# A change to a kernel

A Trainium2 kernel in raw Bass. Each change is traced through the code before it is run; then its result is given, and at the end why.

## The inputs

From the reference program:

~~~python
D_MODEL = 1024
BATCH = 1
SEQ = 256
DEPTH = 1
D_RNN = D_MODEL
N_RNN_BLOCKS = 8
RNN_BLOCK = D_RNN // N_RNN_BLOCKS
RNN_CONV_W = 4
LRU_C = 8.0
D_CONF = D_MODEL
CONF_CONV_W = 31
N_GROUPS = 4
EXPERTS_PER_GROUP = 8
N_EXPERTS = N_GROUPS * EXPERTS_PER_GROUP
TOP_K_IN_GROUP = 2
D_EXPERT = 256
RMS_EPS = 1e-6
LN_EPS = 1e-5
SPLITS = (D_RNN, 2 * D_RNN, 2 * D_RNN + D_CONF, 2 * D_RNN + 2 * D_CONF,
          2 * D_RNN + 2 * D_CONF + D_MODEL)
D_IN_PROJ = 2 * D_RNN + 2 * D_CONF + 2 * D_MODEL
kernel_name = "hawk_conformer_hmoe_block"
_drawn_inputs = setup_inputs
def setup_inputs(seed: int = 0) -> dict:
    key = jax.random.key(seed)
    ks = jax.random.split(key, 24)
    f32 = jnp.float32
    L = DEPTH
    def nrm(k, shape, scale):
        return jax.random.normal(k, shape, f32) * scale
    a0 = jax.random.uniform(ks[6], (L, D_RNN), f32, 0.9, 0.999)
    return {
        "x": jax.random.normal(ks[0], (BATCH, SEQ, D_MODEL), f32),
        "g_mix": 1.0 + nrm(ks[1], (L, D_MODEL), 0.01),
        "w_in": nrm(ks[2], (L, D_MODEL, D_IN_PROJ), D_MODEL ** -0.5),
        "rnn_conv_w": nrm(ks[3], (L, RNN_CONV_W, D_RNN), RNN_CONV_W ** -0.5),
        "rnn_conv_b": nrm(ks[4], (L, D_RNN), 0.01),
        "lru_w_r": nrm(ks[5], (L, N_RNN_BLOCKS, RNN_BLOCK, RNN_BLOCK), RNN_BLOCK ** -0.5),
        "lru_b_r": nrm(ks[7], (L, N_RNN_BLOCKS, RNN_BLOCK), 0.01),
        "lru_w_i": nrm(ks[8], (L, N_RNN_BLOCKS, RNN_BLOCK, RNN_BLOCK), RNN_BLOCK ** -0.5),
        "lru_b_i": nrm(ks[9], (L, N_RNN_BLOCKS, RNN_BLOCK), 0.01),
        "lru_a_param": jnp.log(a0) - jnp.log1p(-a0),
        "w_rnn_out": nrm(ks[10], (L, D_RNN, D_MODEL), D_RNN ** -0.5),
        "conf_conv_w": nrm(ks[11], (L, CONF_CONV_W, D_CONF), CONF_CONV_W ** -0.5),
        "conf_conv_b": nrm(ks[12], (L, D_CONF), 0.01),
        "conf_ln_g": 1.0 + nrm(ks[13], (L, D_CONF), 0.01),
        "conf_ln_b": nrm(ks[14], (L, D_CONF), 0.01),
        "w_conf_out": nrm(ks[15], (L, D_CONF, D_MODEL), D_CONF ** -0.5),
        "w_out": nrm(ks[16], (L, D_MODEL, D_MODEL), D_MODEL ** -0.5),
        "g_ffn": 1.0 + nrm(ks[17], (L, D_MODEL), 0.01),
        "w_group_router": nrm(ks[18], (L, D_MODEL, N_GROUPS), D_MODEL ** -0.5),
        "b_group_router": nrm(ks[19], (L, N_GROUPS), 0.01),
        "w_expert_router": nrm(ks[20], (L, D_MODEL, N_EXPERTS), D_MODEL ** -0.5),
        "b_expert_router": nrm(ks[21], (L, N_EXPERTS), 0.01),
        "w_gate": nrm(ks[22], (L, N_EXPERTS, D_MODEL, D_EXPERT), D_MODEL ** -0.5),
        "w_up": nrm(ks[23], (L, N_EXPERTS, D_MODEL, D_EXPERT), D_MODEL ** -0.5),
        "w_down": nrm(jax.random.fold_in(key, 99), (L, N_EXPERTS, D_EXPERT, D_MODEL), D_EXPERT ** -0.5),
        "g_final": 1.0 + nrm(jax.random.fold_in(key, 100), (D_MODEL,), 0.01),
    }
def setup_inputs(seed=0):
    import zlib
    import numpy as np
    out = dict(_drawn_inputs(seed))
    spreads = {}
    factors = {'g_mix': 12.03,
     'rnn_conv_b': 8.801,
     'lru_b_r': 36.98,
     'lru_b_i': 29.551,
     'conf_ln_g': 200.0,
     'conf_ln_b': 200.0,
     'b_group_router': 21.568,
     'b_expert_router': 64.0,
     'g_final': 181.31,
     'conf_conv_b': 8.0,
     'g_ffn': 8.0}
    for name, (base, spread) in spreads.items():
        noise = np.random.default_rng([zlib.crc32(name.encode()), seed]).standard_normal(out[name].shape)
        drawn = base * np.exp(spread * noise) if base else spread * noise
        out[name] = __import__('jax').numpy.asarray(drawn.astype(out[name].dtype))
    for name, factor in factors.items():
        out[name] = (out[name] * factor).astype(out[name].dtype)
    return out
~~~

## The kernel

This version passes the check below. Parts that the changes do not touch are left out, as marked.

~~~python
import itertools
from contextlib import ExitStack
import concourse.bass as bass
from concourse import mybir
F32 = mybir.dt.float32
F32R = mybir.dt.float32r
BF16 = mybir.dt.bfloat16
I32 = mybir.dt.int32
ALU = mybir.AluOpType
ACT = mybir.ActivationFunctionType
ENG = mybir.EngineType
AX = mybir.AxisListType.X
P = 128
T = 256
TC = T // P
D = 1024
KC = D // P
CONVW = 31
# ... lines 19 to 22 left out
NG = 4
NE = 32
PER_GROUP = NE // NG
FE = 256
FC = FE // P
SLOTS = 64
QUAD = 4
PANEL = 2048
# ... lines 31 to 52 stand in the diff
FIXED_UNITS = FIXED // QUAD * QUAD_UNITS
SPAN_UNITS = NE // QUAD // SPANS * QUAD_UNITS
def rows_quad(quad):
# ... lines 56 to 81 stand in the diff
R_GMIX, R_RCB, R_RCW, R_BR, R_BI, R_A, R_CCB, R_LNG, R_LNB, R_GFFN, R_CCW = 0, 1, 2, 6, 7, 8, 9, 10, 11, 12, 13
NROW = R_CCW + CONVW
def bcast(ap, axis, n):
    shape = list(ap.shape)
    shape[axis] = n
    return ap.broadcast_to(shape)
def build(nc, x, g_mix, w_in, rnn_conv_w, rnn_conv_b, lru_w_r, lru_b_r, lru_w_i, lru_b_i, lru_a_param,
          w_rnn_out, conf_conv_w, conf_conv_b, conf_ln_g, conf_ln_b, w_conf_out, w_out, g_ffn,
          w_group_router, b_group_router, w_expert_router, b_expert_router, w_gate, w_up, w_down,
          g_final, out):
    stack = ExitStack()
    mixer_mem = ExitStack()
    def sb(name, shape, dt=F32, where=None):
        return (where or stack).enter_context(nc.sbuf_tensor(name, shape, dt))
# ... lines 96 to 101 left out
    def sem(name):
        return stack.enter_context(nc.semaphore(name))
    with stack:
        ps = stack.enter_context(nc.psum_tensor("ps", [P, 8, 512], F32))
        with ExitStack() as alias:
            ring = sb("ring", [P, 2 * LOW, PANEL], F32, alias)
        ring_r = sb("ring_r", [P, 2 * LOW, PANEL], F32R)
        with ExitStack() as alias:
            hres = sb("hres", [P, TC, D], F32, alias)
            actT = sb("actT", [P, KC, T], F32, alias)
        extra = sb("extra", [P, 2, PANEL])
# ... lines 113 to 119 stand in the diff
        ones_b = sb("ones_b", [P, P], BF16)
# ... lines 121 to 134 stand in the diff
        capacity = sb("capacity", [P, MAX_ROUNDS - 1])
        selT = sb("selT", [P, 2, T], F32R)
        wslot = sb("wslot", [P, 2])
        ssp = sb("ssp", [P, TC, SEG])
        u_hi = sb("u_hi", [P, KC, T], F32R, mixer_mem)
        u_lo = sb("u_lo", [P, KC, T], F32R, mixer_mem)
        MIXER = [("bufB", 0), ("bufG", 0), ("cpad", CONVW - 1), ("bufC", 0), ("bufD", 0), ("gateB", 0),
                 ("bufA", RNNW - 1), ("gateA", 0)]
        with ExitStack() as alias:
            bufB, bufG, cpad, bufC, bufD, gateB, bufA, gateA = (
                sb(name, [P, KC, T + pad], F32, alias) for name, pad in MIXER)
        _, bufG_r, cpad_r, bufC_r, _, _, bufA_r, gateA_r = (
            sb(name + "_r", [P, KC, T + pad], F32R, mixer_mem) for name, pad in MIXER)
        vecs = bufB[0:NROW, 0:4, :].rearrange("p a b -> p (a b)")
        gmix = bufD[0:KC, 0, 0:P]
        diag = bufG[:, 0, :]
# ... lines 151 to 169 stand in the diff
            mask = sb("mask", [P, TC, NE], BF16, alias)
        y_hi = sb("y_hi", [P, D], F32R, moe_mem)
        y_lo = sb("y_lo", [P, D], F32R, moe_mem)
        sel = sb("sel", [P, TC, QUAD * SLOTS], F32R, moe_mem)
        sgate = sb("sgate", [P, FE], F32, moe_mem)
        with ExitStack() as alias:
# ... lines 176 to 182 stand in the diff
        router_in = sem("router_in")
        gffn_in = sem("gffn_in")
        gfin_in = sem("gfin_in")
        mixw_full = [sem(f"mixw_full{i}") for i in range(SEG)]
        ex_full = [sem(f"ex_full{i}") for i in range(RING)]
# ... lines 188 to 245 left out
        act_hT = sem("act_hT")
        dve_gw = sem("dve_gw")
        pe_logit = sem("pe_logit")
# ... lines 249 to 256 stand in the diff
        dve_mask = sem("dve_mask")
        dve_rank = sem("dve_rank")
        pe_rankT = sem("pe_rankT")
        dve_comb = sem("dve_comb")
# ... lines 261 to 268 left out
        pe_gather = sem("pe_gather")
        act_xslot = sem("act_xslot")
# ... lines 271 to 308 left out
        group_ps = ps[:, 7, T + TC * (NG + NE):T + TC * (NG + NE) + TC * NG].rearrange("p (t g) -> p t g", t=TC)
# ... lines 310 to 314 left out
            return ps[:, m % LRU_BANKS, 0:T]
        def gate_acc(i, j):
            return ps[:, 4 + i % 2, j * T:(j + 1) * T]
# ... lines 318 to 332 stand in the diff
        def pairs_done(b):
            return block_experts(b)[0] // 2 if b < BLOCKS else PAIRS
        def slot_kn(t, s):
            return t[:, s, :].rearrange("p (k n) -> p k n", k=KC)
        param_rows = [(R_GMIX, g_mix), (R_CCW, conf_conv_w[0]), (R_RCW, rnn_conv_w[0]), (R_RCB, rnn_conv_b),
                      (R_CCB, conf_conv_b), (R_GFFN, g_ffn),
                      (R_BR, lru_b_r.rearrange("l h j -> l (h j)")),
# ... lines 340 to 371 stand in the diff
                else:
                    sp.wait_ge(pe_down, pair + (2 if part == DOWN_ROWS else second + 1))
            def placed(at):
                return nc.values_load(order_e[0:1, bass.ds(at, 1)], engines=[ENG.SP], min_val=0, max_val=NE - 1)
            order = [(seg, p) for p in range(SEG) for seg in (SEG_CVAL, SEG_CGATE)]
            order += [(seg, p) for seg in (SEG_RNN, SEG_GELU, SEG_GA, SEG_GB, 6, 7, 8) for p in range(SEG)]
            for k in range(NMIX):
                if k >= SEG:
                    sp.wait_ge(pe_chunk, KC + 2 * (k - SEG + 1))
                seg, p = order[k]
                if seg < 6:
                    src = win_v[:, :, seg * D + p * PN: seg * D + (p + 1) * PN]
                else:
                    src = tail_v[seg - 6][:, :, p * PN:(p + 1) * PN]
# ... lines 386 to 390 left out
                else:
                    sp.dma_start(slot_kn(ring, MIX_SLOT + k % SEG), src).then_inc(mixw_full[k % SEG], 16)
                if k == HALVED - 1:
                    for r, v in param_parts:
                        sp.dma_start(vecs[r:r + v.shape[0], :], v).then_inc(vec_in, 16)
                if k == 5:
                    for w, v in enumerate((lru_w_r, lru_w_i)):
                        sp.dma_start(lruw[:, w, :, :], v[0].rearrange("h i j -> i h j")).then_inc(lruw_in, 16)
                if k == K_GB:
                    sp.dma_start(wrt[:, :, 0:NG], rows_by_chunk(w_group_router[0])).then_inc(router_in, 16)
# ... lines 401 to 424 stand in the diff
                experts = unit_places(n) if n < FIXED_UNITS else [placed(e) for e in unit_places(n)]
                place_free(0, n)
                load_unit(n, experts=experts)
            sp.wait_ge(rounds_ready, 1)
            n_rounds = nc.values_load(rounds[0:1, 0:1], engines=[ENG.SP], min_val=1, max_val=MAX_ROUNDS)
            with loop(ENG.SP, 1, n_rounds * SPANS) as i:
                for n in range(SPAN_UNITS):
                    experts = [placed(i % SPANS * (NE // SPANS) + e) for e in unit_places(n)]
                    place_free(i, n)
                    load_unit(n, experts=experts)
            sp.wait_ge(pe_gu, n_rounds * PAIRS)
            sp.dma_start(gfin, bcast(g_final.rearrange("(a d) -> a d", a=1), 0, P)).then_inc(gfin_in, 16)
            for tc in range(TC):
                for half in range(2):
                    cols = slice(half * D // 2, (half + 1) * D // 2)
                    if (tc, half) == LAST_OUT:
                        sp.wait_ge(gp_out, 1)
                    else:
                        sp.wait_ge(dve_out, 2 * tc + half + 1)
                    sp.dma_start(out_v[:, tc, cols], hres[:, tc, cols]).then_inc(out_done, 16)
            sp.wait_ge(out_done, 16 * 2 * TC)
        @block.gpsimd
        def _(gp):
            n = [0]
            def link(ins):
                n[0] += 1
                ins.then_inc(gp_step, 1)
                gp.wait_ge(gp_step, n[0])
            link(gp.memset(ident[:, :], 0.0))
            link(gp.memset(ones[:, :], 1.0))
            link(gp.affine_select(out=ident[:, :], in_=ident[:, :], compare_op=ALU.not_equal, fill=1.0, base=0,
                                  pattern=[[-1, P]], channel_multiplier=1))
            gp.memset(stat[:, 21:22], RMS_EPS).then_inc(gp_eps, 1)
            link(gp.memset(ones_b[:, :], 1.0))
            link(gp.affine_select(out=tri_b[:, :], in_=ones_b[:, :], compare_op=ALU.is_gt, fill=0.0, base=0,
                                  pattern=[[1, P]], channel_multiplier=-1))
            link(gp.memset(stat[:, 20:21], LN_EPS))
            link(gp.memset(bufA[:, :, 0:RNNW - 1], 0.0))
            link(gp.memset(cpad[:, :, 0:CONVW - 1], 0.0))
            link(gp.iota(iota_s[:, :], pattern=[[1, SLOTS]], base=1, channel_multiplier=0,
                         allow_small_or_imprecise_dtypes=True))
            link(gp.iota(desc[:, :], pattern=[[-1, NE]], base=NE, channel_multiplier=0,
                         allow_small_or_imprecise_dtypes=True))
            for kind, width in enumerate((SLOTS, SLOTS // 2)):
# ... lines 469 to 480 stand in the diff
                    link(gp.memset(place_slots[:, GROUP_PLACE[u]:GROUP_PLACE[u + 1]], float(SLOTS)))
            rank_first = 0
            for first, last in RANK_PLACES:
                link(gp.iota(place_d[:, first:last], pattern=[[-1, last - first]], base=NE - rank_first,
                             channel_multiplier=0, allow_small_or_imprecise_dtypes=True))
                rank_first += last - first
            link(gp.iota(capacity[:, :], pattern=[[SLOTS // 2, MAX_ROUNDS - 1]], base=SLOTS // 2, channel_multiplier=0,
                         allow_small_or_imprecise_dtypes=True))
            link(gp.iota(place_k[:, 0:1], pattern=[[0, 1]], base=0, channel_multiplier=1,
                         allow_small_or_imprecise_dtypes=True))
            link(gp.memset(place_k[:, 1:2], -1.0))
            link(gp.affine_select(out=place_k[:, 1:2], in_=place_k[:, 1:2], compare_op=ALU.is_ge, fill=0.0,
                                  base=-FIXED, pattern=[[0, 1]], channel_multiplier=1))
            link(gp.iota(place_k[:, 2:3], pattern=[[0, 1]], base=NE, channel_multiplier=-1,
                         allow_small_or_imprecise_dtypes=True))
            gp.affine_select(out=place_k[:, 2:3], in_=place_k[:, 2:3], compare_op=ALU.is_ge, fill=float(NE - FIXED),
                             base=FIXED, pattern=[[0, 1]], channel_multiplier=-1).then_inc(gp_place, 1)
            for k in POOL_LO:
                gp.wait_ge(act_whi, SPLIT.index(k) + 1)
                for part in range(WLO_PARTS):
                    cols = slice(part * PANEL // WLO_PARTS, (part + 1) * PANEL // WLO_PARTS)
# ... lines 502 to 513 stand in the diff
        @block.scalar
        def _(act):
            act.dma_start(gmix, g_mix.rearrange("a (c p) -> (a c) p", p=P)).then_inc(gmix_in, 16)
# ... lines 517 to 526 left out
            act.activation(stat[:, 4:6], stat[:, 0:2], ACT.Sqrt, scale=1.0 / D, bias=stat[:, 21:22]).then_inc(act_std, 1)
            act.wait_ge(dve_gmix, 1)
            for c in range(KC):
                act.wait_ge(pe_uT, c // 2 + 1)
                act.activation(actT[:, c, :], ps[:, 4 + c // 2, c % 2 * T:(c % 2 + 1) * T], ACT.Copy,
                               scale=lsc[:, 6, c:c + 1]).then_inc(act_xg, 1)
            for b in range(4):
                act.wait_ge(dve_uT, b + 1)
                act.activation(uT_pair(u_hi, b), uT_pair(u_full, b), ACT.Copy).then_inc(act_evac, 2)
# ... lines 536 to 544 left out
            def weight_hi(k):
                act.wait_ge(mixw_full[k % SEG], 16 * (k // SEG + 1))
                act.activation(ring_r[:, HI_SLOT + k % SEG, :], ring[:, MIX_SLOT + k % SEG, :], ACT.Copy
                               ).then_inc(act_whi, 1)
            def take_panel(k, func, dst, chunks=(0, 1)):
                for m in [2 * k + j for j in chunks]:
                    c = m % KC
                    act.wait_ge(pe_chunk, KC + m + 1)
                    act.activation(dst[:, c, 0:T], ps[:, m % 4, 0:T], func).then_inc(act_evac, 1)
# ... lines 554 to 655 left out
            for h, half in enumerate(C_HALVES):
                act.wait_ge(dve_lru, 4 + h)
                act.activation(bufA_r[:, half, 0:T], chunks(state)[:, half, :], ACT.Copy).then_inc(act_split, 1)
# ... lines 659 to 666 left out
            act.activation(lnw[:, 2, :], ps[:, 5, 0:T], ACT.Sqrt, scale=1.0 / D, bias=stat[:, 20:21]).then_inc(act_sq, 1)
# ... lines 668 to 670 left out
            for h, half in enumerate(C_HALVES):
                for c in C_CHUNKS[h]:
                    act.activation(bufC[:, c, :], cpad[:, c, CONVW - 1:], ACT.Silu, scale=par[:, c, R_LNG:R_LNG + 1],
                                   bias=par[:, c, R_LNB:R_LNB + 1]).then_inc(act_silu, 1)
                act.wait_ge(act_silu, (h + 1) * KC // 2)
                act.activation(cpad_r[:, half, 0:T], bufC[:, half, :], ACT.Copy).then_inc(act_split, 1)
# ... lines 677 to 679 left out
            for p in range(SEG):
                weight_hi(K_YB + 2 + p)
                for c in (2 * p, 2 * p + 1):
                    act.wait_ge(dve_yb, 2 * c + 2)
                    act.activation(bufA_r[:, c, 0:T], gateA[:, c, :], ACT.Copy).then_inc(act_split, 1)
# ... lines 685 to 694 left out
            def take_hT(p):
                for c in (2 * p, 2 * p + 1):
                    act.wait_ge(pe_hT, c + 1)
                    act.activation(actT[:, c, :], ps[:, c % 2, 0:T], ACT.Copy).then_inc(act_hT, 1)
# ... lines 699 to 705 left out
            take_hT(SEG - 1)
            act.wait_ge(dve_rstd2, 1)
            act.wait_ge(dve_hg, 2 * SEG)
# ... lines 709 to 719 stand in the diff
            act.activation(stat[:, 2:4], stat[:, 8:10], ACT.Exp).then_inc(act_rexp, 1)
            def weighted_hi(pair, downs, weights):
                act.wait_ge(pe_down, downs)
                act.wait_ge(dve_ws, weights)
                act.activation(y_hi[:, :], ps[:, 6:8, :].rearrange("p a b -> p (a b)"), ACT.Copy,
                               scale=wslot[:, pair:pair + 1]).then_inc(act_yhi, 1)
            count = count_register(ENG.Activation)
            with loop(ENG.Activation, 0, count) as r:
# ... lines 728 to 744 stand in the diff
                        if pair == 0:
                            weighted_hi(0, r * PAIRS + pairs_done(2 * u + 1), r * NE + 2 * pairs_done(2 * u + 1))
                act.wait_ge(dve_ws, (r + 1) * NE)
                for half in range(2):
                    act.wait_ge((pe_down_half, pe_down)[half], (r + 1) * PAIRS)
                    act.activation(y_hi[:, half * 512:(half + 1) * 512], ps[:, 6 + half, :], ACT.Copy,
                                   scale=wslot[:, 1:2]).then_inc(act_yhi, 1)
# ... lines 752 to 758 stand in the diff
            act.wait_ge(act_fssq, 1)
            act.activation(stat[:, 4:5], stat[:, 0:1], ACT.Sqrt, scale=1.0 / D, bias=stat[:, 21:22]).then_inc(act_fstd, 1)
            act.wait_ge(dve_fin, 1)
            act.activation(stat[:, 5:6], stat[:, 1:2], ACT.Sqrt, bias=stat[:, 21:22]).then_inc(act_fstd, 1)
            act.wait_ge(dve_fin, 3)
            act.activation(last_cols, ps[:, 3, :], ACT.Copy, scale=stat[:, 7:8]).then_inc(act_last, 1)
        @block.vector
        def _(v):
# ... lines 767 to 771 left out
            def link(ins):
                v.wait_ge(dve_step, step(ins))
            def weight_lo(k):
                v.wait_ge(act_whi, SPLIT.index(k) + 1)
                v.tensor_tensor(ring_r[:, MIX_SLOT + k % SEG, :], ring[:, MIX_SLOT + k % SEG, :],
                                ring_r[:, HI_SLOT + k % SEG, :].bitcast(F32), ALU.subtract).then_inc(dve_wlo, 1)
            def operand_lo(count, lo, full, hi):
                v.wait_ge(act_split, count - 1)
                v.tensor_tensor(lo, full, hi.bitcast(F32), ALU.subtract).then_inc(dve_split, 1)
# ... lines 781 to 801 left out
            for half, hi_sem, lo_sem in ((0, act_whi_early, dve_wlo_early), (1, act_whi, dve_wlo)):
                cols = slice(half * PANEL // 2, (half + 1) * PANEL // 2)
                v.wait_ge(hi_sem, 1)
                v.tensor_tensor(ring_r[:, MIX_SLOT + 1, cols], ring[:, MIX_SLOT + 1, cols],
                                ring_r[:, HI_SLOT + 1, cols].bitcast(F32), ALU.subtract).then_inc(lo_sem, 1)
            v.wait_ge(pe_par, 1)
            v.tensor_copy(par[:, :, :].rearrange("p k r -> p (k r)"), par_ps).then_inc(par_ready, 1)
# ... lines 809 to 881 left out
            def sum_chunks(src):
                v.tensor_reduce(lnw[:, 1, :], src.rearrange("p c t -> p t c"), AX, ALU.add).then_inc(dve_chunks, 1)
# ... lines 884 to 889 left out
            for h, half in enumerate(C_HALVES):
                cols = slice(h * D, (h + 1) * D)
# ... lines 892 to 908 left out
            v.tensor_tensor(centred, centred, bcast(lnw[:, 0:1, :], 1, KC), ALU.mult).then_inc(dve_norm, 1)
# ... lines 910 to 914 left out
            for p in range(SEG):
# ... lines 916 to 921 left out
                    operand_lo(6 + c, gateA_r[:, c, :], gateA[:, c, :], bufA_r[:, c, 0:T])
                weight_lo(K_YB + 2 + p)
            def ffn_gain(p):
# ... lines 925 to 931 stand in the diff
                for tc in range(TC):
                    v.wait_ge(pe_wout, 2 * p + tc + 1)
                    hcol = hres[:, tc, p * PN:(p + 1) * PN]
# ... lines 935 to 944 left out
            v.wait_ge(act_ssq, TC + 2 * SEG)
            link(v.tensor_reduce(stat[:, 0:2], ssp[:, :, :], AX, ALU.add))
            v.tensor_scalar(stat[:, 2:4], stat[:, 0:2], 1.0 / D, RMS_EPS, ALU.mult, ALU.add).then_inc(dve_var, 1)
# ... lines 948 to 953 left out
            for tc in range(TC):
                last = step(v.scalar_tensor_tensor(out=logit_ps[:, tc, :], in0=ps[:, 2 + tc, 0:NG + NE],
                                                   scalar=stat[:, 6 + tc:7 + tc], in1=brt[:, :],
                                                   op0=ALU.mult, op1=ALU.add))
            v.wait_ge(dve_step, last)
# ... lines 959 to 966 left out
            is_top, q_e, first, rest, rank_in, q_2 = (route_ps[:, a, :, :] for a in (0, 1, 2, 3, 4, 1))
            kept, first_in, second = (rt[:, a, :, :] for a in (4, 11, 8))
# ... lines 969 to 975 left out
            v.tensor_tensor(rt[:, 0, :, 0:NG], gl, bcast(col(12), 2, NG), ALU.subtract).then_inc(dve_route, 1)
# ... lines 977 to 1015 left out
            for tc in range(TC):
                last = step(v.scalar_tensor_tensor(out=rank_in[:, tc, :], in0=ps[:, 6, NE * tc:NE * (tc + 1)],
# ... lines 1018 to 1021 left out
            def fill_sel(u, ranks):
                first, n = group_places(u)
# ... lines 1024 to 1160 left out
        def _(pe):
# ... lines 1162 to 1283 left out
            def h_transposes(p):
                for c in (2 * p, 2 * p + 1):
                    if c >= 2:
                        pe.wait_ge(act_hT, c - 1)
                    for tc in range(TC):
                        pe.wait_ge(dve_h, 2 * p + tc + 1)
                        last = pe.transpose(ps[:, c % 2, tc * P:(tc + 1) * P], hres[:, tc, c * P:(c + 1) * P],
                                            ident[:, :])
                    last.then_inc(pe_hT, 1)
            def logits(p):
                for c in (2 * p, 2 * p + 1):
                    pe.wait_ge(act_hT, c + 1)
                    for tc in range(TC):
                        last = pe.matmul(ps[:, 2 + tc, 0:NG + NE], actT[:, c, tc * P:(tc + 1) * P], wrt[:, c, :],
# ... lines 1298 to 1318 left out
            logits(SEG - 1).then_inc(pe_logit, 1)
            pe.wait_ge(gp_step, 16)
            pe.wait_ge(gp_place, 1)
            for b in range(4):
# ... lines 1323 to 1326 left out
                last = pe.matmul(ps[:, b, :], ident[:, :], hres[:, b // 2, b % 2 * 512:(b % 2 + 1) * 512],
                                 start=True, stop=False, skip_group_check=True)
            last.then_inc(pe_h_in, 1)
# ... lines 1330 to 1339 left out
            for tc in range(TC):
                last = pe.transpose(ps[0:NE, 7, tc * P:(tc + 1) * P], rt[:, 11, tc, :], ident[:, :])
            last.then_inc(pe_rankT, 1)
            keep_warm(1)
            def place_ranks():
# ... lines 1345 to 1347 left out
                for tc in range(TC):
                    pe.matmul(ranks_ps[:, tc * NE:(tc + 1) * NE], rankT0[:, tc * P:(tc + 1) * P],
                              place[:, 2, :], start=True, stop=True)
                pe.matmul(rankT_ps, place[:, 2, :], rankT0[:, :], start=True, stop=True).then_inc(pe_place, 1)
            def scatter(pair, y, halves=(0, 1), stop=False):
                for nn in halves:
                    for tc in range(TC):
                        last = pe.matmul(ps[:, 2 * tc + nn, :], selT[:, pair, tc * P:(tc + 1) * P],
# ... lines 1356 to 1379 stand in the diff
                    b = 2 * u + pair
                    first, count = block_experts(b)
                    width = P // count
                    if pair == 1:
                        pe.wait_ge(act_hidT, g * 2 + 1)
                    seconds = range(2) if count == QUAD else (pair,)
                    at_end = u == GROUPS - 1 and pair == 1
                    if at_end:
                        pe.wait_ge(dve_selT, g + 1)
# ... lines 1389 to 1410 stand in the diff
                                         start=(tc == 0), stop=(tc == TC - 1))
                    last.then_inc(pe_ws, 1)
                    if pair == 1:
                        pe.wait_ge(dve_selT, g + 1)
                    if b:
                        scatter(1 - pair, y_hi)
                    pe.wait_ge(dve_hid, g * 2 + (pair + 1))
                    for f in range(FC):
                        last = pe.transpose(ps[:, 4, f * P:(f + 1) * P], hid[:, f * P:(f + 1) * P], ident[:, :])
                    last.then_inc(pe_hidT, 1)
                    if b:
                        scatter(1 - pair, y_lo)
# ... lines 1423 to 1444 stand in the diff
                                                 start=(f == 0), stop=(f == FC - 1), skip_group_check=True)
                            if f == FC - 1:
                                last.then_inc((pe_down_half, pe_down)[nn], count // 2)
            count = count_register(ENG.PE)
            with loop(ENG.PE, 0, count) as i:
# ... lines 1450 to 1454 left out
                for half in range(2):
                    pe.wait_ge(act_yhi, i * ROUND_COPIES + (BLOCKS + half))
                    scatter(1, y_hi, halves=(half,))
                for half in range(2):
                    pe.wait_ge(dve_ylo, i * ROUND_COPIES + (BLOCKS + half))
# ... lines 1460 to 1464 left out
def kernel(**inputs):
# ... lines 1466 to 1470 left out
    for name in _INS:
        a = np.ascontiguousarray(inputs[name])
        arrays[f"in_{name}"] = a
        args.append(nc.dram_tensor(f"in_{name}", a.shape, mybir.dt.from_np(a.dtype), kind="ExternalInput").ap())
# ... lines 1475 to 1479 left out
~~~

## The check

Each version is built for the chip and then run in the instruction-level simulator with its race detector on. The run must end, and the outputs must be finite and agree with the reference within bounds. A version can fail by a data race, a semaphore race, a deadlock, NaN or inf, wrong values, a read of memory that it has not written, or a refusal by the build. The simulator fills memory that was never written with NaN and refuses most reads of bytes that still belong to an earlier tile.

## Change 1, to the kernel above

~~~diff
--- before.py
+++ after.py
@@ -31,22 +31,21 @@
 PN = PANEL // KC
 SEG = D // PN
 NMIX = 9 * SEG
-UNITS = 6
-RING = 10
+RING = 22
 PAIRS = NE // 2
-WIDE_GROUP = (False, True, False, True, False)
+WIDE_GROUP = (False, False, True, True, False)
 WIDE_EXPERTS = QUAD * sum(WIDE_GROUP)
 NEXT = 2 * QUAD
 GROUPS = len(WIDE_GROUP)
 BLOCKS = 2 * GROUPS
 GROUP_PLACE = [0, *itertools.accumulate(QUAD if wide else 2 * QUAD for wide in WIDE_GROUP)]
 FIXED = 8
-RANK_PLACES = [(0, 8), (8, 12), (20, 24), (12, 20), (24, 32)]
+RANK_PLACES = [(0, 8), (16, 24), (8, 16), (24, 32)]
 NARROW_FIXED = slice(0, FIXED)
 ROUND_COPIES = BLOCKS + 1
 LAST_OUT = (TC - 1, 1)
 MAX_ROUNDS = T // (SLOTS // 2)
-QUAD_UNITS = 6
+QUAD_UNITS = 12
 ROWS_QUAD = 3
 GATE, UP, DOWN_ROWS, DOWN = range(4)
 SPANS = 2
@@ -56,26 +55,28 @@
     return quad % (SPAN_UNITS // QUAD_UNITS) == ROWS_QUAD
 def quad_part(n):
     quad, m = divmod(n, QUAD_UNITS)
-    return quad, (GATE, UP, DOWN_ROWS if rows_quad(quad) else DOWN)[m // 2], m % 2
+    return quad, (GATE, UP, DOWN_ROWS if rows_quad(quad) else DOWN)[m // 4], m // 2 % 2, m % 2
 def unit_places(n):
-    quad, part, second = quad_part(n)
+    quad, part, second, j = quad_part(n)
     if part == DOWN_ROWS:
-        return [QUAD * quad + j for j in range(QUAD)]
-    return [QUAD * quad + 2 * second + j for j in range(2)]
+        return [QUAD * quad + 2 * j, QUAD * quad + 2 * j + 1]
+    return [QUAD * quad + 2 * second + j]
 def landed(n):
-    return sum(16 * (4 if quad_part(m)[1] == DOWN_ROWS else 2) for m in range(n % RING, n + 1, RING))
+    return sum(16 * len(unit_places(m)) for m in range(n % RING, n + 1, RING))
 def last_in(slot):
     return slot + (SPAN_UNITS - 1 - slot) // RING * RING
 def group_places(u):
     return GROUP_PLACE[u], GROUP_PLACE[u + 1] - GROUP_PLACE[u]
 SECOND = 512.0
 LOW = 6
+HIGH = 18
+GAIN_PLACE, OUT_PLACE = RING - 2, RING - 1
 K_RNN, K_GELU, K_GA, K_GB, K_YA, K_YB, K_WOUT = (n * SEG for n in range(2, 9))
 SPLIT = list(range(1, NMIX))
 POOL_LO = list(range(2, K_YB + 1)) + [K_WOUT + 2, K_WOUT + 3]
 DVE_LO = [k for k in SPLIT if k not in POOL_LO]
 HI_SLOT, MIX_SLOT = SEG, 2 * SEG
-GFIN_SLOT = 4
+GFIN_SLOT = 8
 HALVED = 2
 LRU_BANKS = 6
 WLO_PARTS = 2
@@ -113,7 +114,6 @@
         with ExitStack() as alias:
             hidT = sb("hidT", [P, FC, P], F32, alias)
             place = sb("place", [NE, 3, NE], F32, alias)
-        par = sb("par", [P, KC, NROW])
         ident = sb("ident", [P, P])
         ones = sb("ones", [P, P])
         tri_b = sb("tri_b", [P, P], BF16)
@@ -121,14 +121,12 @@
         with ExitStack() as alias:
             rankT0 = sb("rankT0", [NE, T], F32, alias)
             order_e = sb("order_e", [1, NE], I32, alias)
-        wrt = sb("wrt", [P, KC, NG + NE])
-        brt = sb("brt", [P, NG + NE])
         stat = sb("stat", [P, 22])
         rounds = sb("rounds", [P, 1], I32)
         iota_s = sb("iota_s", [P, SLOTS])
         desc = sb("desc", [P, NE])
         slot_no = sb("slot_no", [P, 2])
-        block_row = sb("block_row", [NE, BLOCKS, P], BF16)
+        ident_b = sb("ident_b", [NE, NE], BF16)
         place_k = sb("place_k", [NE, 3])
         place_d = sb("place_d", [NE, NE])
         place_slots = sb("place_slots", [P, NE + NEXT])
@@ -151,19 +149,21 @@
         lruw = gateB[:, :, :].rearrange("p (w a) (h j) -> p w (a h) j", w=2, h=2)
         lsc = sb("lsc", [P, 8, KC], F32, mixer_mem)
         lnw = sb("lnw", [P, 3, T], F32, mixer_mem)
+        par = sb("par", [P, KC, NROW], F32, mixer_mem)
+        wrt = sb("wrt", [P, KC, NG + NE], F32, mixer_mem)
+        brt = sb("brt", [P, NG + NE], F32, mixer_mem)
         mixer_mem.close()
         moe_mem = stack
-        ring_high = sb("ring_high", [P, 2 * (RING - 1 - LOW), PANEL], F32, moe_mem)
+        ring_high = sb("ring_high", [P, HIGH - 2 * LOW, PANEL], F32, moe_mem)
         rank = sb("rank", [P, TC, NE + NEXT], F32, moe_mem)
         comb_hl = sb("comb_hl", [P, TC, NE, 2], F32R, moe_mem)
         place_c = sb("place_c", [NE, 3], F32, moe_mem)
         with ExitStack() as alias:
             gffn = sb("gffn", [P, D], F32, alias)
-        hn_hi = sb("hn_hi", [P, TC, D], F32R, moe_mem)
-        with ExitStack() as alias:
-            hg = sb("hg", [P, TC, D], F32, alias)
-        hn_lo = sb("hn_lo", [P, TC, D], F32R, moe_mem)
-        xslot = sb("xslot", [P, KC, QUAD * SLOTS], F32, moe_mem)
+        ring_gain = sb("ring_gain", [P, PANEL], F32, moe_mem)
+        hn = sb("hn", [P, TC, D], F32, moe_mem)
+        ring_out = sb("ring_out", [P, PANEL], F32, moe_mem)
+        xslot = sb("xslot", [P, KC, P], F32, moe_mem)
         with ExitStack() as alias:
             rt = sb("rt", [P, 12, TC, NE], F32, alias)
             logit = sb("logit", [P, TC, NG + NE], F32, alias)
@@ -176,7 +176,7 @@
             secondT = sb("secondT", [NE, T], F32, alias)
         hid = sb("hid", [P, FE], F32, moe_mem)
         rankT = sb("rankT", [NE, T], BF16, moe_mem)
-        gfin = ring[:, 2 * GFIN_SLOT, 0:D]
+        gfin = ring[:, GFIN_SLOT, 0:D]
         x_in = [sem(f"x_in{tc}") for tc in range(TC)]
         vec_in = sem("vec_in")
         lruw_in = sem("lruw_in")
@@ -249,8 +249,6 @@
         dve_rstd2 = sem("dve_rstd2")
         dve_hg = sem("dve_hg")
         act_scaled = sem("act_scaled")
-        act_hn = sem("act_hn")
-        gp_hn = sem("gp_hn")
         dve_route = sem("dve_route")
         act_rexp = sem("act_rexp")
         pe_rank = sem("pe_rank")
@@ -318,15 +316,22 @@
         def rnn_acc(i, j):
             return ps[:, 4 + i % 2, j * T:(j + 1) * T]
         u_full = bufC
+        GATHERS = KC // 2 + 2
+        def first_gather(c):
+            return ps[:, 4 + c % 2, 0:2 * P]
         def uT_pair(t, b):
             return t[:, 2 * b:2 * b + 2, :].rearrange("p a b -> p (a b)")
         def by_stride(row):
             return row.rearrange("p (k a) -> p a k", k=KC)
         def unit(n):
             u = n % RING
-            if u == RING - 1:
-                return extra
-            return ring[:, 2 * u:2 * u + 2, :] if u < LOW else ring_high[:, 2 * (u - LOW):2 * (u - LOW) + 2, :]
+            if u == GAIN_PLACE:
+                return ring_gain[:, :]
+            if u == OUT_PLACE:
+                return ring_out[:, :]
+            if u >= HIGH:
+                return extra[:, u - HIGH, :]
+            return ring[:, u, :] if u < 2 * LOW else ring_high[:, u - 2 * LOW, :]
         def block_experts(b):
             first, n = group_places(b // 2)
             return first + b % 2 * n // 2, n // 2
@@ -340,32 +345,31 @@
                       (R_BI, lru_b_i.rearrange("l h j -> l (h j)")), (R_A, lru_a_param),
                       (R_LNG, conf_ln_g), (R_LNB, conf_ln_b)]
         param_parts = [(r + a, v[a:min(a + 16, v.shape[0]), :]) for r, v in param_rows for a in range(0, v.shape[0], 16)]
-        last_cols = xslot[:, 4:6, :].rearrange("p a b -> p (a b)")
+        last_cols = hn[:, 1, 0:512]
         moments = logit[:, 0, 0:12].rearrange("p (h a) -> p h a", h=2)
         block = stack.enter_context(nc.Block())
         @block.sync
         def _(sp):
             for tc in range(TC):
                 sp.dma_start(hres[:, tc, :], x_v[:, tc, :]).then_inc(x_in[tc], 16)
-            def load_unit(n, quarters=range(4), experts=None):
-                _, part, second = quad_part(n)
+            def load_unit(n, experts=None):
+                _, part, second, _ = quad_part(n)
                 experts = experts or unit_places(n)
                 dst, full = unit(n), ex_full[n % RING]
-                for quarter in quarters:
-                    j = quarter // 2
-                    if part == DOWN_ROWS:
-                        src = w_down[0, bass.ds(experts[quarter], 1), :, :].rearrange("a (f p) n -> p (a f) n", p=P)
-                        sp.dma_start(dst[:, j, quarter % 2 * D:(quarter % 2 + 1) * D], src[:, second, :]).then_inc(full, 16)
-                    elif quarter % 2 == 0:
-                        src = {GATE: w_gate, UP: w_up, DOWN: w_down}[part][0, bass.ds(experts[j], 1), :, :]
-                        sp.dma_start(dst[:, j, :], src.rearrange("a (p k) n -> p (a k n)", p=P)).then_inc(full, 16)
+                if part == DOWN_ROWS:
+                    for j in range(2):
+                        src = w_down[0, bass.ds(experts[j], 1), :, :].rearrange("a (f p) n -> p (a f) n", p=P)
+                        sp.dma_start(dst[:, j * D:(j + 1) * D], src[:, second, :]).then_inc(full, 16)
+                else:
+                    src = {GATE: w_gate, UP: w_up, DOWN: w_down}[part][0, bass.ds(experts[0], 1), :, :]
+                    sp.dma_start(dst, src.rearrange("a (p k) n -> p (a k n)", p=P)).then_inc(full, 16)
             def place_free(span, n):
                 if n >= RING:
                     n -= RING
                 else:
                     n = last_in(n)
                     span -= 1
-                quad, part, second = quad_part(n)
+                quad, part, second, _ = quad_part(n)
                 pair = span * (PAIRS // SPANS) + 2 * quad
                 if part < DOWN_ROWS:
                     sp.wait_ge((pe_gu_half, pe_gu)[part], pair + second + 1)
@@ -401,24 +405,29 @@
                     sp.dma_start(wrt[:, :, NG:], rows_by_chunk(w_expert_router[0])).then_inc(router_in, 16)
                     sp.dma_start(brt[:, 0:NG], bcast(b_group_router, 0, P)).then_inc(router_in, 16)
                     sp.dma_start(brt[:, NG:], bcast(b_expert_router, 0, P)).then_inc(router_in, 16)
-                if K_RNN <= k < K_GA:
-                    load_unit((k - K_RNN) // 4, ((k - K_RNN) % 4,))
-                if K_YB - 1 <= k < K_WOUT - 1:
-                    load_unit(LOW, (k - K_YB + 1,))
+                if K_RNN <= k < K_GA and (k - K_RNN) % 2 == 0:
+                    load_unit((k - K_RNN) // 2)
+                if k in (K_YB - 1, K_YB + 1):
+                    load_unit(2 * LOW + (k - K_YB + 1) // 2)
                 if K_WOUT - 1 <= k <= K_WOUT:
                     if k == K_WOUT - 1:
                         sp.wait_ge(dve_chunks, 2)
-                    load_unit(LOW + 1, (2 * (k - K_WOUT + 1),))
+                    load_unit(2 * LOW + 2 + k - K_WOUT + 1)
             sp.wait_ge(pe_chunk, KC + 8 * KC)
             sp.wait_ge(dve_yb, 1)
             sp.dma_start(gffn[:, :], bcast(g_ffn, 0, P)).then_inc(gffn_in, 16)
-            load_unit(LOW + 2)
-            for p in (1, 3):
+            for n in (2 * LOW + 4, 2 * LOW + 5):
+                load_unit(n)
+            for p in range(SEG):
                 sp.wait_ge(pe_wout, 2 * (p + 1))
-                for s in (HI_SLOT + p, MIX_SLOT + p):
-                    load_unit(s // 2)
+                for n in (HI_SLOT + p, MIX_SLOT + p):
+                    load_unit(n)
+            load_unit(OUT_PLACE)
+            sp.wait_ge(dve_hg, 2 * SEG)
+            load_unit(GAIN_PLACE)
             sp.wait_ge(pe_h_in, 1)
-            load_unit(RING - 1)
+            for n in (HIGH, HIGH + 1):
+                load_unit(n)
             for n in range(RING, SPAN_UNITS):
                 if n == FIXED_UNITS:
                     sp.wait_ge(dve_order, 1)
@@ -469,12 +478,9 @@
                 for first in range(0, P, width):
                     link(gp.iota(slot_no[first:first + width, kind:kind + 1], pattern=[[0, 1]], base=1,
                                  channel_multiplier=1, allow_small_or_imprecise_dtypes=True))
-            link(gp.memset(block_row[:, :, :], 0.0))
-            for b in range(BLOCKS):
-                first, count = block_experts(b)
-                rows = block_row[:, b, :].rearrange("q (h s) -> q h s", h=count)
-                link(gp.affine_select(out=rows, in_=rows, compare_op=ALU.not_equal, fill=1.0, base=-first,
-                                      pattern=[[-1, count], [0, P // count]], channel_multiplier=1))
+            link(gp.memset(ident_b[:, :], 0.0))
+            link(gp.affine_select(out=ident_b[:, :], in_=ident_b[:, :], compare_op=ALU.not_equal, fill=1.0, base=0,
+                                  pattern=[[-1, NE]], channel_multiplier=1))
             link(gp.memset(place_slots[:, :], float(SLOTS // 2)))
             for u in range(GROUPS):
                 if WIDE_GROUP[u]:
@@ -502,12 +508,6 @@
                     gp.tensor_tensor(ring_r[:, MIX_SLOT + k % SEG, cols], ring[:, MIX_SLOT + k % SEG, cols],
                                      ring_r[:, HI_SLOT + k % SEG, cols].bitcast(F32), ALU.subtract
                                      ).then_inc(gp_wlo, 1)
-            for half in range(2):
-                cols = slice(half * D // 2, (half + 1) * D // 2)
-                for tc in range(TC):
-                    gp.wait_ge(act_hn, half * TC + tc + 1)
-                    gp.tensor_tensor(hn_lo[:, tc, cols], hg[:, tc, cols], hn_hi[:, tc, cols].bitcast(F32),
-                                     ALU.subtract).then_inc(gp_hn, 1)
             gp.wait_ge(gfin_in, 16)
             gp.wait_ge(act_last, 1)
             gp.tensor_tensor(hres[:, TC - 1, 512:], last_cols, gfin[:, 512:], ALU.mult).then_inc(gp_out, 1)
@@ -709,11 +709,8 @@
             for half in range(2):
                 cols = slice(half * D // 2, (half + 1) * D // 2)
                 for tc in range(TC):
-                    act.activation(hg[:, tc, cols], hg[:, tc, cols], ACT.Copy, scale=stat[:, 6 + tc:7 + tc]
+                    act.activation(hn[:, tc, cols], hn[:, tc, cols], ACT.Copy, scale=stat[:, 6 + tc:7 + tc]
                                    ).then_inc(act_scaled, 1)
-                for tc in range(TC):
-                    act.wait_ge(act_scaled, half * TC + tc + 1)
-                    act.activation(hn_hi[:, tc, cols], hg[:, tc, cols], ACT.Copy).then_inc(act_hn, 1)
             act.wait_ge(dve_route, 1)
             act.activation(rt[:, 1, :, 0:NG], rt[:, 0, :, 0:NG], ACT.Exp).then_inc(act_rexp, 1)
             act.wait_ge(dve_route, 2)
@@ -728,17 +725,25 @@
                 for u in range(GROUPS):
                     g = r * GROUPS + u
                     for c in range(KC // 2):
-                        act.wait_ge(pe_gather, g * (KC // 2) + (c + 1))
-                        act.activation(xslot[:, 2 * c:2 * c + 2, :].rearrange("p a b -> p (a b)"), ps[:, 4 + c % 2, :],
+                        act.wait_ge(pe_gather, g * GATHERS + (c + 1))
+                        act.activation(xslot[:, 2 * c:2 * c + 2, :].rearrange("p a b -> p (a b)"), first_gather(c),
                                        ACT.Copy).then_inc(act_xslot, 1)
+                    def second_slots(half):
+                        act.wait_ge(pe_gather, g * GATHERS + (KC // 2 + 1 + half))
+                        act.activation(xslot[:, KC // 2 * half:KC // 2 * (half + 1), :].rearrange("p a b -> p (a b)"),
+                                       ps[:, 7, :], ACT.Copy).then_inc(act_xslot, 1)
                     if u:
                         weighted_hi(1, r * PAIRS + pairs_done(2 * u), r * NE + 2 * pairs_done(2 * u))
                     for pair in range(2):
                         act.wait_ge(pe_gu, r * PAIRS + pairs_done(2 * u + pair + 1))
                         act.activation(sgate[:, :], ps[:, 4, 0:FE], ACT.Silu).then_inc(act_sg, 1)
+                        if pair == 0:
+                            second_slots(0)
                         act.wait_ge(pe_hidT, g * 2 + (pair + 1))
                         act.activation(hidT[:, :, :].rearrange("p a b -> p (a b)"), ps[:, 4, 0:FE], ACT.Copy
                                        ).then_inc(act_hidT, 1)
+                        if pair == 0:
+                            second_slots(1)
                         if u == 0 and pair == 0:
                             act.wait_ge(rounds_ready, 1)
                             nc.regs_mov(count, nc.values_load(rounds[0:1, 0:1], engines=[ENG.Activation], min_val=1, max_val=MAX_ROUNDS))
@@ -752,7 +757,7 @@
             n_rounds = nc.snap(count, min_val=1, max_val=MAX_ROUNDS)
             ready(ACT.Sqrt, 2)
             act.wait_ge(pe_scat, n_rounds * (2 * ROUND_COPIES))
-            act.activation(xslot[:, 0:4, :].rearrange("p a b -> p (a b)"),
+            act.activation(hn[:, 0, :],
                            ps[:, 0:2, :].rearrange("p a b -> p (a b)"), ACT.Square,
                            accum_out=stat[:, 0:1]).then_inc(act_fssq, 1)
             act.wait_ge(gp_eps, 1)
@@ -925,7 +930,7 @@
                 for tc in range(TC):
                     v.wait_ge(dve_h, 2 * p + tc + 1)
                     cols = slice(p * PN, (p + 1) * PN)
-                    v.tensor_tensor(by_stride(hg[:, tc, :])[:, cols.start // KC:cols.stop // KC, :],
+                    v.tensor_tensor(by_stride(hn[:, tc, :])[:, cols.start // KC:cols.stop // KC, :],
                                     hres[:, tc, cols].rearrange("p (a k) -> p a k", k=KC),
                                     gffn[:, cols].rearrange("p (a k) -> p a k", k=KC), ALU.mult).then_inc(dve_hg, 1)
             for p in range(SEG):
@@ -1356,24 +1361,32 @@
                                          y[:, nn * 512:(nn + 1) * 512], start=False, stop=stop,
                                          skip_group_check=True)
                 last.then_inc(pe_scat, 1)
-            pe.wait_ge(gp_hn, TC)
+            pe.wait_ge(act_scaled, TC)
             def mixture_step(i, u):
                 g = i * GROUPS + u
-                def block_unit(b, part, second):
+                def block_unit(b, part, second, j):
                     n = block_experts(b)[0] // QUAD * QUAD_UNITS
-                    n += [quad_part(n + m)[1:] for m in range(QUAD_UNITS)].index((part, second))
+                    n += [quad_part(n + m)[1:] for m in range(QUAD_UNITS)].index((part, second, j))
                     span, n = i * SPANS + n // SPAN_UNITS, n % SPAN_UNITS
                     pe.wait_ge(ex_full[n % RING], span * landed(last_in(n % RING)) + landed(n))
                     return unit(n)
+                def gather(dst, pair, c):
+                    for tc in range(TC):
+                        last = pe.matmul(dst, hn[:, tc, c * P:(c + 1) * P],
+                                         sel[:, tc, pair * P:(pair + 1) * P].bitcast(F32),
+                                         start=(tc == 0), stop=(tc == TC - 1))
+                    return last
+                def second_slots(half):
+                    for c in range(KC // 2 * half, KC // 2 * (half + 1)):
+                        last = gather(ps[:, 7, c % 4 * P:(c % 4 + 1) * P], 1, c)
+                    last.then_inc(pe_gather, 1)
                 pe.wait_ge(dve_sel, g + 1)
                 for c in range(KC):
                     if c >= 4 and c % 2 == 0:
-                        pe.wait_ge(act_xslot, g * (KC // 2) + (c // 2 - 1))
+                        pe.wait_ge(act_xslot, g * GATHERS + (c // 2 - 1))
                     if c == KC // 2:
-                        pe.wait_ge(gp_hn, 2 * TC)
-                    for t, (part, tc) in enumerate([(a, b) for a in (hn_hi, hn_lo) for b in range(TC)]):
-                        last = pe.matmul(ps[:, 4 + c // 2 % 2, c % 2 * T:(c % 2 + 1) * T], part[:, tc, c * P:(c + 1) * P],
-                                         sel[:, tc, :], start=(t == 0), stop=(t == 2 * TC - 1))
+                        pe.wait_ge(act_scaled, 2 * TC)
+                    last = gather(first_gather(c // 2)[:, c % 2 * P:(c % 2 + 1) * P], 0, c)
                     if c % 2:
                         last.then_inc(pe_gather, 1)
                 for pair in range(2):
@@ -1389,22 +1402,25 @@
                     for part in (GATE, UP):
                         if at_end:
                             keep_warm((24, 28)[part])
-                        w = [block_unit(b, part, second).rearrange("p a (k n) -> p a k n", n=FE) for second in seconds]
+                        w = []
                         for k in range(KC):
                             if pair == 0 and part == 0 and k in (0, KC - 2):
-                                pe.wait_ge(act_xslot, g * (KC // 2) + KC // 2 - (k == 0))
+                                pe.wait_ge(act_xslot, g * GATHERS + KC // 2 - (k == 0))
                             for j in range(count):
+                                if k == 0:
+                                    w.append(block_unit(b, part, seconds[j // 2], j % 2).rearrange("p (k n) -> p k n", n=FE))
                                 last = pe.matmul(ps[width * j:width * (j + 1), 4, part * FE:(part + 1) * FE],
-                                                 xslot[:, k, pair * P + j * width:pair * P + (j + 1) * width],
-                                                 w[j // 2][:, j % 2, k, :], start=(k == 0), stop=(k == KC - 1),
+                                                 xslot[:, k, j * width:(j + 1) * width],
+                                                 w[j][:, k, :], start=(k == 0), stop=(k == KC - 1),
                                                  skip_group_check=True)
                         last.then_inc((pe_gu_half, pe_gu)[part], count // 2)
                         if u == pair == part == 0:
                             place_ranks()
-                    if pair == 0:
-                        pe.wait_ge(dve_comb, 1)
                     if b:
                         pe.wait_ge(dve_ylo, i * ROUND_COPIES + b)
+                    if pair == 0:
+                        second_slots(0)
+                        pe.wait_ge(dve_comb, 1)
                     for tc in range(TC):
                         last = pe.matmul(ps[:, 6, 0:2 * count], sel[:, tc, pair * P:(pair + 1) * P],
                                          comb_hl[:, tc, first:first + count, :].rearrange("p a b -> p (a b)"),
@@ -1423,22 +1439,30 @@
                     if pair == 0:
                         pe.wait_ge(dve_rankT, 1)
                         for a in range(2):
-                            last = pe.matmul(ps[:, 5, a * T:(a + 1) * T], block_row[:, 2 * u + a, :], rankT[:, :],
-                                             start=True, stop=True)
+                            e, n = block_experts(2 * u + a)
+                            rows = bcast(ident_b[:, e:e + n].rearrange("q (e s) -> q e s", s=1), 2, P // n)
+                            last = pe.matmul(ps[:, 5, a * T:(a + 1) * T], rows, rankT[:, :], start=True, stop=True)
                         last.then_inc(pe_bc, 1)
+                        pe.wait_ge(act_xslot, g * GATHERS + (KC // 2 + 1))
+                        second_slots(1)
                     pe.wait_ge(act_hidT, g * 2 + (pair + 1))
                     pe.wait_ge(dve_ws, i * NE + 2 * pairs_done(b + 1))
                     by_pair = not rows_quad(first // QUAD)
-                    if by_pair:
-                        w = [block_unit(b, DOWN, second)[:, j, :] for second in seconds for j in range(2)]
+                    w = []
                     for f in range(FC):
                         if not by_pair:
-                            rows = block_unit(b, DOWN_ROWS, f)
-                            w = [rows[:, (first + j) % QUAD // 2, (first + j) % 2 * D:((first + j) % 2 + 1) * D]
-                                 for j in range(count)]
+                            w = []
                         at = f * D if by_pair else 0
                         for nn in range(2):
+                            if pair == f == 0 and nn == 1:
+                                pe.wait_ge(act_xslot, (g + 1) * GATHERS)
                             for j in range(count):
+                                if len(w) == j:
+                                    if by_pair:
+                                        w.append(block_unit(b, DOWN, seconds[j // 2], j % 2))
+                                    else:
+                                        e = (first + j) % QUAD
+                                        w.append(block_unit(b, DOWN_ROWS, f, e // 2)[:, e % 2 * D:(e % 2 + 1) * D])
                                 last = pe.matmul(ps[width * j:width * (j + 1), 6 + nn, :],
                                                  hidT[:, f, width * j:width * (j + 1)],
                                                  w[j][:, at + nn * 512:at + (nn + 1) * 512],
~~~

### Trace

1. Hunks in order.
- Constants: RING 22, QUAD_UNITS 12, wide groups now u=2,3, RANK_PLACES reordered, GFIN_SLOT 8.
- Unit helpers: one unit is one 2048-column panel; quad_part gains j.
- SBUF: par, wrt, brt move into mixer_mem; block_row becomes ident_b; hn_hi/hn_lo/hg become one hn; ring_gain, ring_out are new; xslot is halved.
- Semaphores act_hn, gp_hn go; GATHERS = 6.
- unit(), last_cols, load_unit, place_free and the SP preload sequence.
- Pool: ident_b is built and the low subtraction removed.
- ACT: scales hn, copies 256-column gathers, adds second_slots.
- DVE: gain writes hn.
- PE: fp32 gather, second_slots through bank 7, lazy weights, broadcast rows, a bank 7 wait.

2. Places. SEG = 4, SPAN_UNITS = 48, FIXED_UNITS = 24. GROUP_PLACE = 0,8,16,20,24,32. RANK_PLACES covers 0-8, 16-24, 8-16, 24-32, so every column of place_d is written, and the wide places 16-23 get ranks 8-15. DOWN_ROWS quads are 3 and 7, both narrow.

3. Do units name the right experts? n=0..3 are GATE (second,j) = (0,0),(0,1),(1,0),(1,1), experts 0..3. n=44..47 are quad 3 DOWN_ROWS: second 0,0,1,1 and j 0,1,0,1, experts 12+2j and 13+2j. PE asks for `block_unit(b, DOWN_ROWS, f, e // 2)` and slices `e % 2`, which matches `dst[:, j * D:(j + 1) * D]`. Wide block 4 (first 16, count 2) uses seconds=(0,), j=0,1: places 16, 17. Block 5 uses second 1: 18, 19. These agree.

4. Landing counts. Slot 0 holds 0, 22, 44: 16+16+32 = 64 per span, as `landed(last_in(0))` gives. load_unit increments 16 for a plain unit and 2 x 16 for DOWN_ROWS. The two transfers share a semaphore, but PE waits for their full sum, and the next load waits for PE's use.

5. Slot reuse. n=22 waits pe_gu_half >= 1, met by block 0's +2 after all GATE reads. n=30 takes slot 8, previously n=8 (DOWN, quad 0), and waits pe_down >= 1. In the next span n=0 waits for unit 44, quad 3 DOWN_ROWS, with pe_down pair+2 = 8. Unit 44 is already loaded and PE can consume it without later units, so there is no cycle. gfin in panel 8: the last occupant is n=30, quad 2, m=6, UP, covered by `pe_gu, n_rounds * PAIRS`.

6. Preloads. k=8,10,12,14 load panels 0..3; k=27,29 load 12,13; k=31,32 load 14,15; then 16,17. These are the panels the old quarters loaded at the same k. For p, after pe_wout 2(p+1), panels 4+p and 8+p are loaded; k=32+p uses exactly those slots and PE has finished both tc. Panels 18,19 are `extra`, over hres/actT, after pe_h_in, which follows the logits on PE.

7. Overlay in bytes from the mixer base: bufC 41920, bufD 50112, gateB 58304, bufA 66496, gateA 74784, lsc 82976, lnw 83232, par 86304, wrt 87712, brt 88864, end 89008. New MoE: ring_high 0..49152, ring_gain 49996..58188, hn ..66380, ring_out ..74572, xslot ..78668, y_hi ..82764, y_lo ..86860, sel ..88908, sgate ..89932, hid and rankT ..91468 (unpadded).

8. Does ring_out meet live data? It lies on gateB's tail and bufA. The load follows pe_wout 8, after PE's last read of bufA_r. Where ACT puts the discarded output of its act_ssq squares is in left-out lines, so that cannot be checked. ring_gain covers gffn and bufD: `sp.wait_ge(dve_hg, 2 * SEG)` is all eight gain products, so gffn is finished.

9. par, wrt, brt lie under y_lo, sel and the first bytes of sgate. DVE fills sel only after routing, which needs pe_logit, hence wrt's last read; brt is read earlier on DVE before the waited `dve_step`. par's printed readers are in the mixer. No printed read is late.

10. Space. Outside the overlay, par 1408, wrt 1152, brt 144 and block_row 2560 leave and ident_b 64 enters: -5200. The MoE end goes 87372 to 91468: +4096. Net -1104 against a version that fits. The mixer end rises 2704 against the same -5200. It fits.

11. Pool. The first sixteen links (ten, then two and four slot_no) are unchanged, so `gp_step, 16` means the same. ident_b is linked before gp_place, which PE waits for. affine_select puts 1 where p = e. rows has shape [32, n, 128/n] with step 0: 128 columns, bf16 against bf16 rankT. Each output partition takes its expert's row, as block_row gave. Partitions stay in dim 0; the Trainium skill's page on SBUF says later dims are element steps, and a zero step is one. Whether the builder takes a 3-D stationary operand is not stated.

12. Gather numerics. hn is plain fp32 and sel is bitcast to F32, so both operands are fp32; the hi/lo split is unneeded. Waits `act_scaled, TC` = 2 cover the first half of the columns for both tc, and 4 the second. Removing gp_hn leaves no printed waiter.

13. Gather handshake, g=0: c=0,1 bank 4; c=2,3 bank 5; c=4 waits act_xslot 1; c=6 waits 2. pe_gather reaches 4. GATE waits 3 at k=0 (six chunks ready), then 4 at k=6. ACT copies four times, then waits pe_gu before overwriting xslot. second_slots(0) raises pe_gather to 5, ACT copies to 5; PE waits 5, second_slots(1) raises it to 6; down nn=1 waits 6. g=1 starts at 6 on both sides, and the last group ends at 30.

14. Is there a cycle? ACT order: silu, copy 5, hidT, copy 6. PE order: second 0, transposes (pe_hidT), bc, wait 5, second 1, wait act_hidT, down nn=0, wait 6. ACT does hidT before waiting for gather 6, so both advance. With b > 0 in pair 0, dve_ylo b needs act_yhi for block b-1, issued by `weighted_hi(1, ...)` before the pair loop. No cycle.

15. Bank 7 between blocks. The old down result is read by y_hi and y_lo; `pe.wait_ge(dve_ylo, i * ROUND_COPIES + b)` now stands before second_slots(0). For b=0 of a later round, the end of the previous round waits ylo BLOCKS+1. pair 1 makes no gather. The four 128-column matmul groups in bank 7 close one by one, so the PSUM page's clearing of written-bits by a start harms none.

16. Bank 7 in the first block. Formerly its first writer there was down, after dve_comb, dve_rankT and dve_ws. Now second_slots(0) writes before `pe.wait_ge(dve_comb, 1)`. Does DVE still read bank 7? The rankT transpose used 0:256, but place_ranks reads rankT0, its copied form, so that read should be over. group_ps lies there too, used in routing before sel. The banks of ranks_ps and rankT_ps are in left-out lines. If either is in bank 7, DVE's read races this write; the print does not show it.

17. End. The Square output in hn[:, 0, :] and last_cols in hn[:, 1, 0:512] follow `act.wait_ge(pe_scat, ...)`, after PE's last gather. Shapes match: 1024 and 512 columns.

18. Weighing. Counts, slots, overlays and the handshake close. The riskiest new access is second_slots(0) in bank 7: across blocks the moved dve_ylo wait closes it; for the first block hidden bank choices remain. Next are the DMA into ring_out and the broadcast stationary operand. The forecast is a pass, with a data race as the main alternative.

Verdict before the run: it passes the check (chance of passing: 66 in 100).

### Result

The version was refused by the build.

~~~text
AssertionError: matmul: the stationary operand (lhsT) lowers to [[32, 32], [1, 4], [0, 32]], which must be a [K, M] pattern with exactly one free dimension (got 3 dims including the partition dim); slice or rearrange lhsT so its free dims merge (the compiler back end: "RHS AP can only have one free dimension")
  line 1501, in kernel: build(nc, *args, out)
  line 1165, in build: @block.tensor
  line 1475, in _: mixture_step(i, u)
  line 1444, in mixture_step: last = pe.matmul(ps[:, 5, a * T:(a + 1) * T], rows, rankT[:, :], start=True, stop=True)
~~~

## Trying a fix

Step 11 judged the operand sound and left open whether the builder takes it; it does not. For a narrow block `block_experts` gives n = 4, so `rows` is `ident_b[:, e:e + 4]` repeated P // 4 = 32 times: the message's `[32, 32]` is the partition dim, `[1, 4]` the experts and `[0, 32]` the repeats. Steps 1 and 0 cannot merge, while `lhsT` may have one free dim. The change set this off by replacing the stored `block_row`. A repair must give each output partition its expert's row through one free dim. One matmul per expert does so: one column with step 0 and count P // n, written to that expert's P // n partitions, as the gate and down matmuls do. Restoring `block_row` would cost 2560 bytes again. The other changed stationary slices, of `hn`, `xslot` and `hidT`, have one free dim.

~~~diff
--- before.py
+++ after.py
@@ -1441,6 +1441,8 @@
                         for a in range(2):
                             e, n = block_experts(2 * u + a)
-                            rows = bcast(ident_b[:, e:e + n].rearrange("q (e s) -> q e s", s=1), 2, P // n)
-                            last = pe.matmul(ps[:, 5, a * T:(a + 1) * T], rows, rankT[:, :], start=True, stop=True)
+                            for j in range(n):
+                                last = pe.matmul(ps[P // n * j:P // n * (j + 1), 5, a * T:(a + 1) * T],
+                                                 bcast(ident_b[:, e + j:e + j + 1], 1, P // n), rankT[:, :],
+                                                 start=True, stop=True)
                         last.then_inc(pe_bc, 1)
                         pe.wait_ge(act_xslot, g * GATHERS + (KC // 2 + 1))
~~~

Each operand now lowers to the partition dim and one free dim of step 0, with 32 or 64 columns. The outputs start at partitions 0, 32, 64, 96 or 0, 64, and each group closes at once. `pe_bc` still rises once, on the last matmul, and no space changes. A refusal of the zero step or of the 32-row, 64-column tile is possible. The bank 7 write before `dve_comb` from step 16 also remains untested. Chance of passing: 62 in 100.

The patched version read memory that it had not written, or went out of bounds.

~~~text
RuntimeError: Attempt to read data for sbuf tensor place_k (id: 25) accessed memory that's potentially conflicting with
  - rankT0 (line 96, 
~~~

### A second try, on top of the first

The build now accepts the operand, so the first fault is gone and another shows. A read of `place_k` meets bytes of `rankT0` (line 96 in the message; the rest is cut). Before the change, `rankT0` and `order_e` (1024 + 128) lay exactly over `wrt` (1152), and `hidT` and `place` (1024 + 384) exactly over `par` (1408). The change moved both covers into `mixer_mem`, so `rankT0` now falls on `stat` through `place_k` and beyond, and `hidT` with `place` on `ident`, `ones`, `tri_b` and half of `ones_b`. Step 10 counted that room as freed. Room of their own for all four takes 2560 bytes, which brings the printed total to 213216, above 208 KiB. `hidT` can use `sgate`: ACT writes it after `pe_hidT`, hence likely after DVE's read, and rewrites `sgate` after the next `pe_gu`, behind the down matmuls.

~~~diff
--- before.py
+++ after.py
@@ -112,14 +112,11 @@
             actT = sb("actT", [P, KC, T], F32, alias)
         extra = sb("extra", [P, 2, PANEL])
-        with ExitStack() as alias:
-            hidT = sb("hidT", [P, FC, P], F32, alias)
-            place = sb("place", [NE, 3, NE], F32, alias)
+        place = sb("place", [NE, 3, NE])
         ident = sb("ident", [P, P])
         ones = sb("ones", [P, P])
         tri_b = sb("tri_b", [P, P], BF16)
         ones_b = sb("ones_b", [P, P], BF16)
-        with ExitStack() as alias:
-            rankT0 = sb("rankT0", [NE, T], F32, alias)
-            order_e = sb("order_e", [1, NE], I32, alias)
+        rankT0 = sb("rankT0", [NE, T])
+        order_e = sb("order_e", [1, NE], I32)
         stat = sb("stat", [P, 22])
         rounds = sb("rounds", [P, 1], I32)
@@ -173,4 +170,5 @@
         sel = sb("sel", [P, TC, QUAD * SLOTS], F32R, moe_mem)
         sgate = sb("sgate", [P, FE], F32, moe_mem)
+        hidT = sgate[:, :].rearrange("p (f s) -> p f s", f=FC)
         with ExitStack() as alias:
             secondT = sb("secondT", [NE, T], F32, alias)
~~~

`place`, `rankT0` and `order_e` no longer cover anything live, and `hidT` shares `sgate` in turns that the existing waits order. The patch adds 1536 bytes: 120724 outside plus 91468 in the overlay is 212192, under about 212,800 unless padding takes about 600. Open are the left-out users of `hidT` and `sgate`, the bank 7 write before `dve_comb`, and the `ring_out` load. These hidden places weigh more than the space. Chance of passing: 60 in 100.

The patched version passed the check.

The check passed, so the split broadcast and the new room for the covers hold together; the patched version was not run on a chip. The second try's three edits were tested together, so the sharing of `sgate` by `hidT` was not tested alone, and its order against DVE's read rests partly on left-out lines, as "likely" says. The first try counted the stationary slice of `hidT` among the changed ones; the change leaves that slice as it was. The patch cures both faults and keeps the change. It gives up one matmul per block row for four or two.

## Why change 1 failed

Outside the DoubleRow modes, the build takes a stationary operand only if it lowers to a [K, M] pattern with exactly one free dimension; the one-free-dimension rule comes from the message. Before the change, `block_row[:, 2 * u + a, :]` met it because the repeats were stored as 128 contiguous elements.

The split matmuls of one block row write separate partitions of bank 5, each starting on a quadrant boundary. By the Trainium skill's page on PSUM, a `start=True` therefore clears no bits in the quadrants of a sibling of the same row.

The second fault follows another rule. An `alias` block reserves nothing once it closes: its tensors share bytes with whatever is allocated next. They and whatever is allocated over their bytes must take turns: neither is written where the other still holds data to be read. `par` and `wrt` were exactly such allocations. Moving them into `mixer_mem` left the two blocks in place, and tensors that are still read slid beneath them. The build accepts that layout, and the first refusal hid it, since no version with the old operand reached the simulator.

On a chip. The build refuses this version, so no program exists and nothing reaches a chip.

The trace in hindsight. Step 11 reached the first fault and left it open. It noted that `rows` has shape [32, n, 128/n] with step 0, checked the partition rule and the values, then wrote "Whether the builder takes a 3-D stationary operand is not stated". Step 18 ranked the operand behind bank 7 and still forecast a pass. It was a new form among the printed stationary operands and deserved the first rank among the doubts.

Step 10 passed over the second fault. It let `par` and `wrt` leave as 1408 and 1152 bytes of saved space, so its -5200 and its net -1104 are false as room that can be given away: the covers over both tensors still need those bytes. With them counted, the net is +1456. Step 7 laid out the overlay in bytes but not the tensors outside it, where the closed `alias` blocks stand directly above the removed lines. Step 18's claim that the overlays close is false for the same reason.

The data race suspected in steps 16 and 18 was not borne out. The patched version keeps `second_slots(0)` ahead of `pe.wait_ge(dve_comb, 1)` and passed the race detector.

To carry over. When a stored matmul stationary operand is replaced by a broadcast view, write its lowered [step, count] list: after merging, only the partition dimension and one free dimension may remain, and a [1, n] followed by a [0, m] with both counts above 1 does not merge. When a tensor is moved, removed or shrunk, look at each closed alias block in front of it whose bytes it covered, name what now lies beneath that block, and check that the two are never live together.
